# A change to a kernel

A Trainium2 kernel in Tile. Each change is traced through the code before it is run; then its result is given, and at the end why.

## The inputs

From the reference program:

~~~python
D_MODEL = 1024
BATCH = 1
SEQ = 2048
DEPTH = 1
DEC_BATCH = 8
DEC_SEQ = 8
PAST_LEN = 512
PAGE_SIZE = 128
N_META = 16
MIX_WIDTH = D_MODEL
ATTN_WIDTH = MIX_WIDTH // 2
LRU_WIDTH = MIX_WIDTH - ATTN_WIDTH
HEAD_DIM = 64
N_HEADS = ATTN_WIDTH // HEAD_DIM
LRU_BLOCKS = 8
LRU_BLOCK_W = LRU_WIDTH // LRU_BLOCKS
LRU_C = 8.0
CONV_WIDTH = 4
D_FF = 4 * D_MODEL
Q_BLOCK = 128
RMS_EPS = 1e-6
SB_BIAS_INIT = -6.0
kernel_name = "hymba_stickbreak_rglru_decode_step"
_drawn_inputs = setup_inputs
def setup_inputs(seed: int = 0) -> dict:
    key = jax.random.key(seed)
    ks = jax.random.split(key, 24)
    n_pages = PAST_LEN // PAGE_SIZE
    n_pool = (DEC_BATCH * n_pages * 5) // 4
    f32 = jnp.float32
    nrm = lambda k, s, sc: jax.random.normal(k, s, f32) * sc
    page_table = jax.random.permutation(ks[0], n_pool)[:DEC_BATCH * n_pages].reshape(DEC_BATCH, n_pages).astype(jnp.int32)
    u = jax.random.uniform(ks[1], (DEPTH, LRU_WIDTH), f32, 0.9, 0.999)
    s = u ** (1.0 / LRU_C)
    lru_lambda = jnp.log(s) - jnp.log1p(-s)
    return {
        'x_prompt': nrm(ks[2], (BATCH, SEQ, D_MODEL), 1.0),
        'x_sample': nrm(ks[3], (DEC_BATCH, DEC_SEQ, D_MODEL), 1.0),
        'cache_k': nrm(ks[4], (DEPTH, n_pool, PAGE_SIZE, N_HEADS, HEAD_DIM), 1.0),
        'cache_v': nrm(ks[5], (DEPTH, n_pool, PAGE_SIZE, N_HEADS, HEAD_DIM), 1.0),
        'state_h': nrm(ks[6], (DEPTH, DEC_BATCH, LRU_WIDTH), 0.5),
        'state_conv': nrm(ks[7], (DEPTH, DEC_BATCH, CONV_WIDTH - 1, LRU_WIDTH), 1.0),
        'page_table': page_table,
        'meta_tokens': nrm(ks[8], (N_META, D_MODEL), 1.0),
        'g_mix_pre': 1.0 + nrm(ks[9], (DEPTH, D_MODEL), 0.05),
        'g_mix_post': 1.0 + nrm(ks[10], (DEPTH, D_MODEL), 0.05),
        'g_mlp_pre': 1.0 + nrm(ks[11], (DEPTH, D_MODEL), 0.05),
        'g_mlp_post': 1.0 + nrm(ks[12], (DEPTH, D_MODEL), 0.05),
        'w_in': nrm(ks[13], (DEPTH, D_MODEL, 3 * ATTN_WIDTH + 2 * LRU_WIDTH), D_MODEL ** -0.5),
        'sb_bias': SB_BIAS_INIT + nrm(ks[23], (DEPTH, N_HEADS), 0.1),
        'conv_w': nrm(ks[14], (DEPTH, CONV_WIDTH, LRU_WIDTH), CONV_WIDTH ** -0.5),
        'conv_b': nrm(ks[15], (DEPTH, LRU_WIDTH), 0.01),
        'w_gate_a': nrm(ks[16], (DEPTH, LRU_BLOCKS, LRU_BLOCK_W, LRU_BLOCK_W), LRU_BLOCK_W ** -0.5),
        'b_gate_a': nrm(ks[17], (DEPTH, LRU_WIDTH), 0.1),
        'w_gate_x': nrm(ks[18], (DEPTH, LRU_BLOCKS, LRU_BLOCK_W, LRU_BLOCK_W), LRU_BLOCK_W ** -0.5),
        'b_gate_x': nrm(ks[19], (DEPTH, LRU_WIDTH), 0.1),
        'lru_lambda': lru_lambda,
        'w_out': nrm(ks[20], (DEPTH, MIX_WIDTH, D_MODEL), MIX_WIDTH ** -0.5),
        'w_up': nrm(ks[21], (DEPTH, D_MODEL, D_FF), D_MODEL ** -0.5),
        'w_down': nrm(ks[22], (DEPTH, D_FF, D_MODEL), D_FF ** -0.5),
    }
def setup_inputs(seed=0):
    import zlib
    import numpy as np
    out = dict(_drawn_inputs(seed))
    spreads = {}
    factors = {'sb_bias': 34.712, 'b_gate_a': 2.683, 'cache_k': 8.0, 'cache_v': 8.0}
    for name, (base, spread) in spreads.items():
        noise = np.random.default_rng([zlib.crc32(name.encode()), seed]).standard_normal(out[name].shape)
        drawn = base * np.exp(spread * noise) if base else spread * noise
        out[name] = __import__('jax').numpy.asarray(drawn.astype(out[name].dtype))
    for name, factor in factors.items():
        out[name] = (out[name] * factor).astype(out[name].dtype)
    return out
~~~

## The kernel

This version passes the check below. Parts that the changes do not touch are left out, as marked.

~~~python
import numpy as np
import concourse.bass as bass
import concourse.bacc as bacc
import concourse.tile as tile
from concourse import mybir
from concourse.bass_utils import run_bass_kernel_spmd
F32 = mybir.dt.float32
F32R = mybir.dt.float32r
BF16 = mybir.dt.bfloat16
I32 = mybir.dt.int32
AF = mybir.ActivationFunctionType
ALU = mybir.AluOpType
PSUM = bass.MemoryType.PSUM
P = 128
DM = 1024
KC = 8
NH = 8
HD = 64
NMETA = 16
SB = 512
DB = 8
DS = 8
NSAMP = DB * DS
NPAGE = 4
EPS = 1e-6
BIG = -float(2.0**100)
G0 = 1.5957691216057308
G1 = 0.07135481627159986
class Work:
    def __init__(self):
        self.now, self.debt, self.rate = 0.0, 0.0, 0.0
        self.side, self.cur, self.gen = [], None, None
# ... lines 33 to 48 left out
    def tick(self, c):
        self.now += c
        self.debt = min(self.debt + c * self.rate, 8.0)
        while self.debt > 0 and self.step():
            pass
    def burst(self, us):
        d = self.debt
        self.debt = us
        while self.debt > 0 and self.step():
            pass
        self.debt = d
# ... lines 60 to 66 left out
def _program(tc, I, O, NSB, NSC):
    nc = tc.nc
    pools = {"left": [], "right": []}
    work = Work()
# ... lines 71 to 81 left out
    def T(p, shape, dt, tag, bufs=1):
        uid[0] += 1
        return p.tile(shape, dt, name=f"{tag}_{uid[0]}", tag=tag, bufs=bufs)
    ps = pool("ps", space=PSUM)
    const = pool("const")
    wp = pool("wp")
    xp_ = pool("xp")
    att = pool("att", side="right")
# ... lines 90 to 98 left out
    for s in range(NSB):
        for ct in list(range(4, 8)) + list(range(8, 12)) + list(range(0, 4)):
            seq.append(I["w_in"][ct])
        for c in range(4):
            seq.append(I["w_in"][12 + c])
            seq.append(I["w_in"][16 + c])
    out_w = [I["w_out"][hf, kp] for hf in range(2) for kp in range(4)]
    seq += out_w
    for s in range(NSB):
        for sc in range(NSC):
            seq += [I["w_up"][sc * 8 + f] for f in range(8)]
            seq += [I["w_down"][sc, 0, kp] for kp in range(4)]
# ... lines 111 to 116 stand in the diff
            t = T(wp, [P, 1024], F32, "wraw", 2)
            nc.sync.dma_start(t, seq[n].rearrange("p a b -> p (a b)"))
            wraw[n] = t
    def w_split(n):
        if n < len(seq) and n not in wsp:
            w_load(n)
# ... lines 123 to 129 stand in the diff
        n = wpos[0]
        wpos[0] += 1
        w_split(n)
        w_load(n + 1)
        w_split(n + 1)
        w_load(n + 2)
        return wsp.pop(n)
    def gemm(ahi, alo, chunks, after_k=None):
        whi, wlo = (t.rearrange("p (k m) -> p k m", k=KC) for t in w_next())
        outs = []
        for ci, (a, b) in enumerate(chunks):
            acc = psD()
            o = acc[:, 0:b - a]
            for k in range(KC):
                nc.tensor.matmul(o, whi[:, k, :], ahi(k, a, b), start=(k == 0), stop=False)
                nc.tensor.matmul(o, whi[:, k, :], alo(k, a, b), start=False, stop=False)
                nc.tensor.matmul(o, wlo[:, k, :], ahi(k, a, b), start=False, stop=(k == KC - 1))
                if after_k is not None and ci == len(chunks) - 1:
                    after_k(k)
                if k in (2, 5, 7):
                    work.tick(0.64 * (b - a) / SB * (3 if k < 7 else 2))
            outs.append(o)
        return outs
    def gemm_nat(hi, lo, rows, sample, evac, after=None):
        accs = [psD() for _ in range(rows)]
# ... lines 155 to 161 stand in the diff
                    if j < rows:
                        h, l = hi(k, j), lo(k, j)
                        nc.tensor.matmul(accs[j], h, whi[:, kk, :], start=st, stop=False)
                        nc.tensor.matmul(accs[j], l, whi[:, kk, :], start=False, stop=False)
                        nc.tensor.matmul(accs[j], h, wlo[:, kk, :], start=False, stop=sp)
                    else:
                        h = sample(k)
                        nc.tensor.matmul(sacc, h, whi[:, kk, :], start=st, stop=False)
                        nc.tensor.matmul(sacc, h, wlo[:, kk, :], start=False, stop=sp)
                if kp == 3:
                    evac(j, accs[j] if j < rows else sacc)
                if after is not None:
                    after(kp, j)
                work.tick(1.28)
    nhalf = T(const, [P, 1], F32, "nhalf")
    nc.vector.memset(nhalf, -0.5)
    def rstd_of(parts, rows):
        ms = T(xp_, [P, 1], F32, "ms", 6)
        if len(parts) == 1:
            nc.vector.tensor_scalar(ms[:rows], parts[0], EPS, None, op0=ALU.add)
        else:
            nc.vector.scalar_tensor_tensor(ms[:rows], parts[0], EPS, parts[1], op0=ALU.add, op1=ALU.add)
        r = T(xp_, [P, 1], F32, "rstd", 6)
        nc.gpsimd.tensor_tensor(r[:rows], ms[:rows], nhalf[:rows], op=ALU.pow)
        return r
    def mean_sq(src, rows):
        junk = T(xp_, [P, DM], BF16, "junk", 1)
        ss = T(xp_, [P, 1], F32, "ss", 12)
        w = src.shape[-1]
        nc.scalar.activation(junk[:rows, 0:w], src, AF.Square, scale=1.0 / 32.0, accum_out=ss[:rows])
        return ss[:rows]
    def xsrc(s, j):
        return I["x_prompt"][(4 * s + j) * P:(4 * s + j + 1) * P, :]
    xpool = [None]
    def x_load(src, rows):
        t = T(xpool[0], [P, DM], F32, "x", 2)
        nc.sync.dma_start(t[:rows], src)
        return t
    def xpose_k(ys, k, gT, hi, lo, extra=None):
        t = psT()
        for j, y in enumerate(ys):
            nc.tensor.transpose(t[:, j * P:(j + 1) * P], y[:, k * P:(k + 1) * P], ident)
        n = len(ys) * P
        nc.scalar.activation(hi[:, 0:n], t[:, 0:n], AF.Identity, scale=gT[:, k:k + 1])
        nc.vector.scalar_tensor_tensor(lo[:, 0:n], t[:, 0:n], gT[:, k:k + 1], hi[:, 0:n].bitcast(F32),
                                       op0=ALU.mult, op1=ALU.subtract)
        if extra is not None:
            y, rows, h2, l2 = extra
            t = psT()
            nc.tensor.transpose(t[:, 0:rows], y[:rows, k * P:(k + 1) * P], ident[:rows, :rows])
            nc.scalar.activation(h2, t[:, 0:rows], AF.Identity, scale=gT[:, k:k + 1])
# ... lines 213 to 224 stand in the diff
        st = {}
        def C(shape, dt, name):
            return T(const, shape, dt, name)
        def C1(shape, dt, name):
            return T(p1, shape, dt, name)
        gt = C([P, 2, KC], F32, "gT")
        nc.sync.dma_start(gt, I["gT"])
        st["g_pre"], st["g_mlp"] = gt[:, 0], gt[:, 1]
        identb = C([P, P], BF16, "identb")
        nc.gpsimd.tensor_copy(identb, ident)
        mk = T(p1, [P, P], F32, "spad", 2)
# ... lines 236 to 253 left out
        st.update(bias=bias, nbias=nbias, brow=brow, nbrow=nbrow)
# ... lines 255 to 297 left out
        c4 = C([P, 4], F32, "c4")
        nc.vector.scalar_tensor_tensor(c4, q, 2.0, m, op0=ALU.mult, op1=ALU.add)
        cm8 = C([P, 4], F32, "cm8")
        nc.vector.tensor_scalar(cm8, c4, -8.0, None, op0=ALU.mult)
        nc.vector.tensor_scalar(c4, c4, 4.0, None, op0=ALU.mult)
# ... lines 303 to 314 left out
    W = SB + NMETA + NSAMP
    def first_norms(p1, ahi, alo):
        tiles = [(0, NMETA, I["meta_tokens"])]
# ... lines 318 to 321 left out
        for i, (col, rows, src) in enumerate(tiles):
            xt = T(xp_, [P, DM], F32, "y", 4)
# ... lines 324 to 328 left out
            for b in range(2):
                t = psT()
                tv = t[:, 0:4 * rows].rearrange("p (k r) -> p k r", k=4)
# ... lines 332 to 336 left out
    def prep(s):
        ys = []
# ... lines 339 to 345 left out
    def inproj(s, p1, K, ahi, alo):
        N = SB + (NMETA + NSAMP if s == 0 else 0)
        NP = SB + (NMETA if s == 0 else 0)
        o0 = NMETA if s == 0 else 0
        pos0 = 0 if s == 0 else NMETA + SB * s
        chunks = [(0, 296), (296, 592)] if s == 0 else [(0, SB)]
        hi_ = lambda k, a, b: ahi[:, k, a:b]
        lo_ = lambda k, a, b: alo[:, k, a:b]
        def stage(nm, d, bufs=2):
            return T(p1, [P, W], d, nm, bufs)
        for c in range(4):
            outs = gemm(hi_, lo_, chunks)
            kf, hi, lo = stage("sf", F32), stage("sh", F32R), stage("sl", F32R, 1)
            for (a, b), o in zip(chunks, outs):
                nc.scalar.copy(kf[:, a:b], o)
            nc.sync.dma_start(O["k_prompt"][c * P:(c + 1) * P, pos0:pos0 + NP], kf[:, 0:NP])
            nc.scalar.copy(hi[:, 0:NP], kf[:, 0:NP])
            nc.vector.tensor_tensor(lo[:, 0:NP], kf[:, 0:NP], hi[:, 0:NP].bitcast(F32), op=ALU.subtract)
# ... lines 364 to 400 stand in the diff
                tv = t[0:NMETA, 0:P].rearrange("p (h d) -> p h d", h=2)
                vm = T(p1, [NMETA, 2, 2, HD], F32R, "vm", 2)
                nc.scalar.copy(vm[:, :, 0, :], tv)
                nc.vector.tensor_tensor(vm[:, :, 1, :], tv, vm[:, :, 0, :].bitcast(F32), op=ALU.subtract)
                nc.sync.dma_start(vmd[:, 2 * c:2 * c + 2], vm.rearrange("p h e d -> p h (e d)").bitcast(F32))
                t = psT()
                nc.tensor.transpose(t[0:NSAMP, 0:P], vf[:, NP:N], ident)
                nc.scalar.copy(K["vns"][:, c * P:(c + 1) * P], t[0:NSAMP, 0:P])
        held = None
        for c in range(4):
            outs = gemm(hi_, lo_, chunks)
            if held is not None:
                v_rest(*held)
            vf = stage("sf", F32)
            for (a, b), o in zip(chunks, outs):
                nc.scalar.copy(vf[:, a:b], o)
            nc.sync.dma_start(O["v_prompt"][c * P:(c + 1) * P, pos0:pos0 + NP], vf[:, 0:NP])
            if s == 0:
                nc.sync.dma_start(O["v_sample"][c * P:(c + 1) * P, :], vf[:, NP:N])
            held = (c, vf)
        for c in range(4):
            outs = gemm(hi_, lo_, chunks)
            if held is not None:
                v_rest(*held)
                held = None
            hi, lo = stage("sh", F32R), stage("sl", F32R, 1)
# ... lines 427 to 437 stand in the diff
                    src = outs[1][64 * hh:64 * hh + 64, a0:a0 + NSAMP].rearrange("p (t b q) -> p t b q", t=4, b=2)
                    for bb in range(2):
# ... lines 440 to 488 stand in the diff
            else:
                nc.gpsimd.tensor_copy(xp[:, 0:3], K["convc"][:, c, :])
            for (a, b), o in zip(chunks, outs):
# ... lines 492 to 498 stand in the diff
                                               op0=ALU.mult, op1=ALU.add)
            if s == 0:
                spad = T(p1, [P, DB, DS + 3], F32, "spad", 2)
                nc.gpsimd.tensor_copy(spad[:, :, 0:3], K["sconv"][:, c])
                nc.gpsimd.tensor_copy(spad[:, :, 3:3 + DS], xp[:, 3 + NP:3 + N].rearrange("p (b t) -> p b t", b=DB))
                nc.gpsimd.tensor_copy(K["csamp"][:, c], spad[:, :, DS:DS + 3])
                xs = xc[:, NP:N].rearrange("p (b t) -> p b t", b=DB)
                nc.vector.tensor_scalar(xs, spad[:, :, 0:DS], cw[:, c, 0:1], K["cb"][:, c:c + 1], op0=ALU.mult, op1=ALU.add)
                for j in range(1, 4):
                    nc.vector.scalar_tensor_tensor(xs, spad[:, :, j:j + DS], cw[:, c, j:j + 1], xs, op0=ALU.mult, op1=ALU.add)
            nxt = None
            if c == 2 and s + 1 < NSB:
                ys = prep(s + 1)
            if c == 3 and s + 1 < NSB:
                def nxt(k):
                    if k > 0:
                        xpose_k(ys, k - 1, K["g_pre"], ahi[:, k - 1], alo[:, k - 1])
            outs = gemm(hi_, lo_, chunks, after_k=nxt)
            if nxt is not None:
                nxt(KC)
            g = T(p1, [P, W], F32, "g")
# ... lines 520 to 533 stand in the diff
            nc.sync.dma_start(O["conv_prompt"], K["convc"])
        if s == 0:
            nc.sync.dma_start(O["h_sample"], K["hsamp"])
            nc.sync.dma_start(O["conv_sample"], K["csamp"])
    WB = 9
    def chain(S, n, bias, nbias, carry):
        beta = T(att, [P, 512], F32, "beta", WB)
        keep = T(att, [P, 512], F32, "keep", 2)
        pb = T(att, [P, 513], F32, "pb", 2)
        nc.scalar.activation(keep[:, 0:n], S, AF.Sigmoid, bias=nbias, scale=-0.125)
        nc.scalar.activation(beta[:, 0:n], S, AF.Sigmoid, bias=bias, scale=0.125)
        if carry is None:
            nc.gpsimd.memset(pb[:, n:n + 1], 1.0)
            init = 1.0
        else:
            nc.gpsimd.tensor_copy(pb[:, n:n + 1], carry)
            init = carry
        kr = keep[:, 0:n][:, ::-1]
        nc.vector.tensor_tensor_scan(pb[:, 0:n][:, ::-1], kr, kr, init, op0=ALU.mult, op1=ALU.bypass)
        cn = T(att, [P, 1], F32, "carry", 12)
        nc.gpsimd.tensor_copy(cn, pb[:, 0:1])
        nc.vector.tensor_tensor(beta[:, 0:n], beta[:, 0:n], pb[:, 1:n + 1], op=ALU.mult)
        return beta, cn
    def attn(s, K):
        live = {"w": 0, "kv": 0, "kvt": 0}
        tq, vq, heads = [], [], {}
        step = [0]
# ... lines 561 to 567 stand in the diff
                heads[h] = {"q": q, "kt": kt, "carry": [None] * 4, "out": None}
            return heads.get(h)
        kvs = {}
        def kv_load(n):
            if n < len(groups) and n not in kvs:
                h, g = groups[n]
                t = T(att, [P, 1024], F32R, "kv", 3)
                if g == 0:
# ... lines 576 to 590 stand in the diff
                nc.tensor.matmul(S[:, mask:mask + P], K["identb"], K["maskb"], start=False, stop=True)
            w, H["carry"][i] = chain(S[:, 0:n], n, K["bias"][:, h:h + 1], K["nbias"][:, h:h + 1], H["carry"][i])
            live["w"] += 1
            return w
        def emit_T(it):
            t = psT()
            kn, i0 = it["kn"], it["i0"]
            for (i, w, c0) in it["parts"]:
                nc.tensor.transpose(t[0:kn, i * P:(i + 1) * P], w[:, c0:c0 + kn], ident)
            cs = slice(i0 * P, 512)
            hi = T(att, [P, SB], F32R, "wth", 3)
            lo = T(att, [P, SB], F32R, "wtl", 3)
# ... lines 603 to 606 left out
            vq.append(it)
            return 0.6 * (4 - i0) / 4
        def emit_V(it):
            H, cs, kn = it["H"], it["cs"], it["kn"]
            if it["first"]:
                H["out"] = psO()
            nc.tensor.matmul(H["out"][:, cs], it["v"], it["hi"][0:kn, cs], start=it["first"], stop=False)
            nc.tensor.matmul(H["out"][:, cs], it["v"], it["lo"][0:kn, cs], start=False, stop=it["last"])
            if it["endg"]:
                live["kv"] -= 1
            if it["top"]:
                live["kvt"] -= 1
# ... lines 619 to 632 stand in the diff
                if g == s:
                    head(h + 1) if live["kvt"] < 3 else None
                while live["kv"] > 2:
                    yield None
                kv_load(n)
                kv_load(n + 1)
# ... lines 639 to 650 stand in the diff
                        yield None
                    wtop = logits(H, h, 3, H["kt"][:, 0:P], P, 0)
                    yield 0.6
                ws = []
# ... lines 655 to 661 stand in the diff
                    ws.append(logits(H, h, i, kap, m, mask))
                    if i < 3:
                        yield 1.25 * m / 512
                tl = []
                if g == s:
                    for j in range(3):
                        vap, c0, kn = vt[4 * s + j]
                        tl.append((vap, kn, j, [(i, ws[i], c0) for i in range(j, 4)]))
                    tl.append((H["kt"][:, P:2 * P], P, 3, [(3, wtop, 0)]))
                    vap, c0, kn = vt[4 * s - 1]
                    tl.append((vap, kn, 0, [(i, ws[i], c0) for i in range(4)]))
# ... lines 673 to 683 left out
        src = s_items()
# ... lines 685 to 703 left out
    def sample_attn(K, p1):
# ... lines 705 to 713 left out
        def weights(t_):
# ... lines 715 to 724 left out
            for bb in range(2):
                b = 2 * t_ + bb
                kts = [T(att, [P, 512], F32, "beta", WB) for _ in range(4)]
                for pp in range(2):
                    kp = page(ck, b, pp)
# ... lines 730 to 743 left out
            w, _ = chain(sp, 512, K["brow"], K["nbrow"], carry)
# ... lines 745 to 747 left out
        smix = T(p1, [P, 4, NSAMP], F32, "smix")
        def values(t_):
# ... lines 750 to 765 left out
            for bb in range(2):
                b = 2 * t_ + bb
                for pp in range(2):
                    vp = page(cv, b, pp)
                    yield 0.3, 0.0
                    for e in range(2):
                        for c in range(4):
                            cs = slice(32 * c + 16 * bb, 32 * c + 16 * bb + 16)
                            nc.tensor.matmul(o[:, cs], vp[:, e, c * P:(c + 1) * P], wt[:, 2 * pp + e, cs],
                                             start=False, stop=False)
                        yield 0.3, 0.5
            nc.tensor.matmul(o[:, 0:P], K["zb"], K["zb"], start=False, stop=True)
            ov = o[:, 0:P].rearrange("p (c b h q) -> p c b h q", c=4, b=2, h=2)
            for hh in range(2):
                r = slice(64 * hh, 64 * hh + 64)
                for bb in range(2):
                    b = 2 * t_ + bb
                    nc.scalar.copy(smix[r, :, b * DS:(b + 1) * DS], ov[r, :, bb, hh, :])
            yield 0.5, 0.0
        for t_ in range(4):
# ... lines 786 to 797 stand in the diff
            self.s, self.hi, self.lo, self.px, self.K, self.gB = s, hi, lo, px, K, gB
            self.last = s == NSB - 1
            self.rows = [P] * 4 + ([NSAMP] if self.last else [])
            self.ys, self.parts, self.acc = [None] * 5, [[] for _ in range(5)], None
            self.xl = None
        def x_in(self, j):
            return xsrc(self.s, j) if j < 4 else I["x_sample"]
        def x_mid(self, j):
            return x1d[self.s][P * j:P * j + P, :] if j < 4 else x1s[:, :]
        def x_out(self, j):
# ... lines 808 to 819 stand in the diff
            sm = (lambda k: self.hi[:, k, SB:SB + P]) if self.last else None
            return hi, lo, sm
        def fold(self, o):
            t = T(self.px, [NSAMP, 512], F32, "fold", 2)
            nc.scalar.copy(t, o[NSAMP:P, :])
            nc.vector.tensor_tensor(t, o[0:NSAMP, :], t, op=ALU.add)
            return t
        def out_proj(self):
            hi, lo, sm = self.blocks()
            for hf in range(2):
                cs = slice(512 * hf, 512 * hf + 512)
                def evac(j, o):
                    rows = self.rows[j]
                    if hf == 0:
                        self.ys[j] = T(xp_, [P, DM], F32, "y", 4) if j < 4 else T(self.px, [NSAMP, DM], F32, "ysm")
                    y = self.ys[j]
# ... lines 836 to 849 stand in the diff
                extra = (self.ys[4], NSAMP, self.hi[:, k, SB:SB + NSAMP], self.lo[:, k, SB:SB + NSAMP])
            xpose_k(self.ys[:4], k, self.K["g_mlp"], self.hi[:, k, :], self.lo[:, k, :], extra)
        def up(self, pu, pacc):
            N = SB + (NSAMP if self.last else 0)
            chunks = [(0, 288), (288, 576)] if self.last else [(0, SB)]
            self.us = []
            for f in range(8):
                outs = gemm(lambda k, a, b: self.hi[:, k, a:b], lambda k, a, b: self.lo[:, k, a:b], chunks)
                uf = T(pacc, [P, SB + NSAMP], F32, "uf", 2)[:, 0:N]
                uh = T(pu, [P, SB + (2 * NSAMP if self.last else 0)], F32R, "uh", 8)
                ul = T(pu, [P, SB], F32R, "ul", 8)
# ... lines 861 to 868 left out
        def down(self, sc, hf, pacc, after=None):
            us = self.us
            hi = lambda k, j: us[k][0][:, j * P:(j + 1) * P]
            lo = lambda k, j: us[k][1][:, j * P:(j + 1) * P]
            sm = (lambda k: us[k][0][:, SB:SB + P]) if self.last else None
            cs = slice(512 * hf, 512 * hf + 512)
            if sc == 0 and hf == 0:
                self.acc = [T(pacc, [P, DM], F32, "acc", 4) for _ in range(4)]
                if self.last:
                    self.acc.append(T(self.px, [NSAMP, DM], F32, "accs"))
                self.parts = [[] for _ in range(5)]
            def evac(j, o):
                rows = self.rows[j]
                src = o if j < 4 else self.fold(o)
                acc = self.acc[j]
                if sc == 0:
                    nc.scalar.copy(acc[:rows, cs], src)
                else:
                    nc.vector.tensor_tensor(acc[:rows, cs], src, acc[:rows, cs], op=ALU.add)
                if sc == NSC - 1:
                    self.parts[j].append(mean_sq(acc[:rows, cs], rows))
                    nc.gpsimd.tensor_tensor(acc[:rows, cs], acc[:rows, cs], self.gB[1][:rows, cs], op=ALU.mult)
                    if self.last and self.xl is None:
# ... lines 892 to 905 stand in the diff
    alo = T(p1, [P, KC, W], F32R, "alo")
    first_norms(p1, ahi, alo)
    K = consts(p1)
    work.side = [("s", ("kv", 0), lambda: sample_attn(K, p1))]
    for s in range(NSB):
        work.side.append((("a", s), ("kv", s), lambda s=s: attn(s, K)))
    for s in range(NSB):
        work.rate = RATE1 if s else 0.0
        fin = inproj(s, p1, K, ahi, alo)
        work.burst(4.0)
# ... lines 916 to 919 left out
    work.rate = RATE2
    pacc = xpool[0] = pool("pacc")
# ... lines 922 to 924 left out
    def group(s):
        if s == NSB - 1:
            for i in range(NSB):
                work.need(("a", i))
            close(att, "right")
            px = pool("last", side="right")
            hi = T(px, [P, KC, SB + 2 * NSAMP], F32R, "ahi3")
            lo = T(px, [P, KC, SB + NSAMP], F32R, "alo3")
        else:
            work.need(("a", s))
            px, hi, lo = None, act2[0], act2[1]
        return Group(s, hi, lo, px, K, gB)
    act2 = None
# ... lines 938 to 950 stand in the diff
        if pu is None or cur.last:
            if pu is not None:
                close(pu)
            pu = pool(f"pu{s}")
        for sc in range(NSC):
            cur.up(pu, pacc)
# ... lines 957 to 977 stand in the diff
    T_ = SB * NSB
    A["x_prompt"] = f["x_prompt"].reshape(T_, DM)
    A["x_sample"] = f["x_sample"].reshape(NSAMP, DM)
    A["meta_tokens"] = f["meta_tokens"]
    A["cache_k"] = f["cache_k"].reshape(-1, NH * HD)
    A["cache_v"] = f["cache_v"].reshape(-1, NH * HD)
    A["page_table"] = f["page_table"]
    for n in ("g_mix_pre", "g_mix_post", "g_mlp_post"):
        A[n] = f[n].reshape(DM)
    A["gT"] = np.ascontiguousarray(np.stack([f["g_mix_pre"].reshape(KC, P).T, f["g_mlp_pre"].reshape(KC, P).T], axis=1))
    A["sb_bias"] = f["sb_bias"].reshape(NH)
# ... lines 989 to 1006 left out
    ms = np.full((P, 4, NSAMP), BIG, np.float32)
# ... lines 1008 to 1022 left out
def unlayout(r, NSB=4):
# ... lines 1024 to 1039 left out
    I = {k: nc.dram_tensor("in_" + k, a.shape, mybir.dt.from_np(a.dtype), kind="ExternalInput").ap()
         for k, a in arrays.items()}
# ... lines 1042 to 1046 left out
~~~

## The check

Each version is built for the chip and then run in the instruction-level simulator with its race detector on. The run must end, and the outputs must be finite and agree with the reference within bounds. A version can fail by a data race, a semaphore race, a deadlock, NaN or inf, wrong values, a read of memory that it has not written, or a refusal by the build. The simulator fills memory that was never written with NaN and refuses most reads of bytes that still belong to an earlier tile. Tile gives a tile its slot at its first write; tiles of one tag take their slots in the order in which the code first writes them, while other ready work may be reordered; a deadlock over slots is found when the kernel is built.

## Change 1, to the kernel above

~~~diff
--- before.py
+++ after.py
@@ -111,6 +111,7 @@
             if sc == NSC - 1 and s + 1 < NSB:
                 seq += out_w
             seq += [I["w_down"][sc, 1, kp] for kp in range(4)]
+    pool_until = 20 * NSB
     wraw, wsp, wpos = {}, {}, [0]
     def w_load(n):
         if n < len(seq) and n not in wraw:
@@ -123,7 +124,10 @@
             r = wraw.pop(n)
             hi = T(wp, [P, 1024], F32R, "whi", 2)
             lo = T(wp, [P, 1024], F32R, "wlo", 2)
-            nc.scalar.copy(hi, r)
+            if n < pool_until:
+                nc.gpsimd.tensor_scalar(hi, r, 1.0, None, op0=ALU.mult)
+            else:
+                nc.scalar.copy(hi, r)
             nc.vector.tensor_tensor(lo, r, hi.bitcast(F32), op=ALU.subtract)
             wsp[n] = (hi, lo)
     def w_next():
@@ -155,7 +159,7 @@
         sacc = psO() if sample is not None else None
         for kp in range(4):
             whi, wlo = (t.rearrange("p (k m) -> p k m", k=2) for t in w_next())
-            for j in range(rows + (sacc is not None)):
+            for j in ([rows] if sacc is not None else []) + list(range(rows)):
                 for kk in range(2):
                     k = 2 * kp + kk
                     st, sp = k == 0, k == KC - 1
@@ -213,12 +217,12 @@
             nc.vector.scalar_tensor_tensor(l2, t[:, 0:rows], gT[:, k:k + 1], h2.bitcast(F32),
                                            op0=ALU.mult, op1=ALU.subtract)
     dt = tc.dram_tile
-    qd = [dt([NH, P, 2, SB], F32, name=f"qd{s}") for s in range(NSB)]
-    kvd = [dt([NH, P, 784], F32, name="kvd0")] + [dt([NH, P, 4, 256], F32, name=f"kvd{s}") for s in range(1, NSB)]
+    qd = [dt([NH, HD, 2, SB], F32, name=f"qd{s}") for s in range(NSB)]
+    kvd = [dt([NH, P, 784 if s == 0 else 768], F32, name=f"kvd{s}") for s in range(NSB)]
     ktop = [dt([NH, P, 256], F32, name=f"ktop{s}") for s in range(NSB)]
-    md = [dt([2, P, KC, SB], F32, name=f"md{s}") for s in range(NSB)]
+    md = [dt([P, KC, SB], F32, name=f"md{s}") for s in range(NSB)]
     vmd = dt([NMETA, NH, P], F32, name="vmd")
-    msd = dt([2, P, KC, NSAMP], F32, name="msd")
+    msd = dt([P, KC, NSAMP], F32, name="msd")
     x1d = [dt([4 * P, DM], F32, name=f"x1d{s}") for s in range(NSB)]
     x1s = dt([NSAMP, DM], F32, name="x1s")
     def consts(p1):
@@ -364,37 +368,23 @@
             if s == 0:
                 nc.sync.dma_start(O["k_sample"][c * P:(c + 1) * P, :], kf[:, NP:N])
                 nc.gpsimd.tensor_copy(K["kns"][:, c, :], kf[:, NP:N])
-            for hh in range(2):
-                h = 2 * c + hh
-                for half_, t in ((0, hi), (1, lo)):
-                    r = slice(64 * half_, 64 * half_ + 64)
-                    src = t[64 * hh:64 * hh + 64, :].bitcast(F32)
-                    last = src[:, o0 + 384:o0 + 512]
-                    if s == 0:
-                        nc.sync.dma_start(kvd[0][h, r, 0:400], src[:, 0:400])
-                    else:
-                        nc.sync.dma_start(kvd[s][h, r, 1:4, 0:P], src[:, 0:384].rearrange("p (t k) -> p t k", t=3))
-                    nc.sync.dma_start(ktop[s][h, r, 0:P], last)
-                    if s + 1 < NSB:
-                        nc.sync.dma_start(kvd[s + 1][h, r, 0, 0:P], last)
+            KW = 400 if s == 0 else 384
+            for e, t in ((0, hi), (1, lo)):
+                r = slice(64 * e, 64 * e + 64)
+                nc.sync.dma_start(kvd[s][2 * c:2 * c + 2, r, 0:KW], t[:, 0:KW].bitcast(F32))
+                nc.sync.dma_start(ktop[s][2 * c:2 * c + 2, r, 0:P], t[:, o0 + 384:o0 + 512].bitcast(F32))
         def v_rest(c, vf):
             t = psT()
             for j in range(4):
                 nc.tensor.transpose(t[:, j * P:(j + 1) * P], vf[:, o0 + j * P:o0 + (j + 1) * P], ident)
-            st = T(p1, [P, 4, 2, 2, HD], F32R, "vst", 2)
-            tv = t.rearrange("p (j h d) -> p j h d", j=4, h=2)
+            st = T(p1, [P, 2, 4, 2, HD], F32R, "vst", 2)
+            tv = t.rearrange("p (j h d) -> p h j d", j=4, h=2)
             nc.scalar.copy(st[:, :, :, 0, :], tv)
             nc.vector.tensor_tensor(st[:, :, :, 1, :], tv, st[:, :, :, 0, :].bitcast(F32), op=ALU.subtract)
-            for hh in range(2):
-                h = 2 * c + hh
-                src = st[:, :, hh].rearrange("p j e d -> p j (e d)").bitcast(F32)
-                if s == 0:
-                    nc.sync.dma_start(kvd[0][h, :, 400:784].rearrange("p (j d) -> p j d", j=3), src[:, 0:3])
-                else:
-                    nc.sync.dma_start(kvd[s][h, :, 1:4, P:2 * P], src[:, 0:3])
-                nc.sync.dma_start(ktop[s][h, :, P:2 * P], src[:, 3])
-                if s + 1 < NSB:
-                    nc.sync.dma_start(kvd[s + 1][h, :, 0, P:2 * P], src[:, 3])
+            V0 = 400 if s == 0 else 384
+            st = st.rearrange("p h j e d -> p h (j e d)").bitcast(F32)
+            nc.sync.dma_start(kvd[s][2 * c:2 * c + 2, :, V0:V0 + 384].rearrange("h p d -> p h d"), st[:, :, 0:384])
+            nc.sync.dma_start(ktop[s][2 * c:2 * c + 2, :, P:2 * P].rearrange("h p d -> p h d"), st[:, :, 384:512])
             if s == 0:
                 t = psT()
                 nc.tensor.transpose(t[0:NMETA, 0:P], vf[:, 0:NMETA], ident)
@@ -427,11 +417,8 @@
             for (a, b), o in zip(chunks, outs):
                 nc.scalar.copy(hi[:, a:b], o)
                 nc.vector.tensor_tensor(lo[:, a:b], o, hi[:, a:b].bitcast(F32), op=ALU.subtract)
-            for hh in range(2):
-                for e, t in ((0, hi), (1, lo)):
-                    src = t[64 * hh:64 * hh + 64, o0:o0 + SB].bitcast(F32)
-                    for dup in range(2):
-                        nc.sync.dma_start(qd[s][2 * c + hh, 64 * dup:64 * dup + 64, e, :], src)
+            for e, t in ((0, hi), (1, lo)):
+                nc.sync.dma_start(qd[s][2 * c:2 * c + 2, :, e, :].rearrange("h p n -> (h p) n"), t[:, o0:o0 + SB].bitcast(F32))
             if s == 0:
                 a0 = NP - chunks[1][0]
                 for hh in range(2):
@@ -440,49 +427,54 @@
                         e0 = 16 * bb + 8 * hh
                         nc.scalar.copy(K["Qz"][64 * hh:64 * hh + 64, c, :, bb, e0:e0 + 8], src[:, :, bb, :])
         work.ready.add(("kv", s))
-        def lru(c, xc, gt):
-            r = T(p1, [P, W], F32, "r")[:, 0:N]
-            ii = T(p1, [P, W], F32, "ii")[:, 0:N]
+        rs, iis, gts = [], [], []
+        def gates(c, xc):
+            r = T(p1, [P, W], F32, "r", 2)[:, 0:N]
+            ii = T(p1, [P, W], F32, "ii", 2)[:, 0:N]
             for gi, dst, bv in ((1, ii, "bx"), (0, r, "ba")):
                 for (a, b) in chunks:
                     o = psD()
                     nc.tensor.matmul(o[:, 0:b - a], K["gw"][:, gi, c, :], xc[:, a:b], start=True, stop=True)
                     nc.scalar.activation(dst[:, a:b], o[:, 0:b - a], AF.Sigmoid, bias=K[bv][:, c:c + 1])
-            a_ = T(p1, [P, W], F32, "a")[:, 0:N]
-            b_ = T(p1, [P, W], F32, "g")[:, 0:N]
-            nc.scalar.activation(b_, r, AF.Tanh, scale=K["c4"][:, c:c + 1])
-            nc.scalar.activation(a_, r, AF.Exp, scale=K["cm8"][:, c:c + 1])
-            nc.scalar.activation(b_, b_, AF.Sqrt)
-            nc.vector.scalar_tensor_tensor(b_, a_, 1.0, b_, op0=ALU.add, op1=ALU.mult)
             nc.gpsimd.tensor_tensor(ii, ii, xc[:, 0:N], op=ALU.mult)
-            nc.vector.tensor_tensor(b_, b_, ii, op=ALU.mult)
-            if s == 0:
-                av = a_[:, NP:N].rearrange("p (b t) -> p b t", b=DB)
-                bv = b_[:, NP:N].rearrange("p (b t) -> p b t", b=DB)
-                tm = T(p1, [P, DB], F32, "tm", 2)
-                nc.gpsimd.tensor_tensor(tm, av[:, :, 0], K["h0"][:, c], op=ALU.mult)
-                nc.gpsimd.tensor_tensor(bv[:, :, 0], bv[:, :, 0], tm, op=ALU.add)
-                nc.gpsimd.memset(av[:, :, 0], 0.0)
-            hs = r
-            nc.vector.tensor_tensor_scan(hs, a_, b_, 0.0 if s == 0 else K["hcar"][:, c:c + 1], op0=ALU.mult, op1=ALU.add)
-            nc.gpsimd.tensor_copy(K["hcar"][:, c:c + 1], hs[:, NP - 1:NP])
-            if s == 0:
-                nc.gpsimd.tensor_copy(K["hsamp"][:, c], hs[:, NP:N].rearrange("p (b t) -> p b t", b=DB)[:, :, DS - 1])
-            nc.vector.tensor_tensor(gt, hs, gt, op=ALU.mult)
-            hi, lo = stage("sh", F32R), stage("sl", F32R, 1)
-            nc.scalar.copy(hi[:, o0:N], gt[:, o0:N])
-            nc.vector.tensor_tensor(lo[:, o0:N], gt[:, o0:N], hi[:, o0:N].bitcast(F32), op=ALU.subtract)
-            for e, t in ((0, hi), (1, lo)):
-                nc.sync.dma_start(md[s][e, :, 4 + c, :], t[:, o0:o0 + SB].bitcast(F32))
+            rs.append(r)
+            iis.append(ii)
+            work.tick(1.5)
+        def recur(cs):
+            bs = {c: T(p1, [P, W], F32, "b", 2)[:, 0:N] for c in cs}
+            for c in cs:
+                nc.scalar.activation(bs[c], rs[c], AF.Tanh, scale=K["c4"][:, c:c + 1])
+                nc.scalar.activation(rs[c], rs[c], AF.Exp, scale=K["cm8"][:, c:c + 1])
+            for c in cs:
+                nc.scalar.activation(bs[c], bs[c], AF.Sqrt)
+            for c in cs:
+                a_, b_, hs, gt = rs[c], bs[c], iis[c], gts[c]
+                nc.vector.scalar_tensor_tensor(b_, a_, 1.0, b_, op0=ALU.add, op1=ALU.mult)
+                nc.vector.tensor_tensor(b_, b_, iis[c], op=ALU.mult)
                 if s == 0:
-                    nc.sync.dma_start(msd[e, :, 4 + c, :], t[:, NP:N].bitcast(F32))
-            work.tick(1.5)
+                    av = a_[:, NP:N].rearrange("p (b t) -> p b t", b=DB)
+                    bv = b_[:, NP:N].rearrange("p (b t) -> p b t", b=DB)
+                    tm = T(p1, [P, DB], F32, "tm", 2)
+                    nc.gpsimd.tensor_tensor(tm, av[:, :, 0], K["h0"][:, c], op=ALU.mult)
+                    nc.gpsimd.tensor_tensor(bv[:, :, 0], bv[:, :, 0], tm, op=ALU.add)
+                    nc.gpsimd.memset(av[:, :, 0], 0.0)
+                nc.vector.tensor_tensor_scan(hs, a_, b_, 0.0 if s == 0 else K["hcar"][:, c:c + 1],
+                                             op0=ALU.mult, op1=ALU.add)
+                nc.gpsimd.tensor_copy(K["hcar"][:, c:c + 1], hs[:, NP - 1:NP])
+                if s == 0:
+                    nc.gpsimd.tensor_copy(K["hsamp"][:, c], hs[:, NP:N].rearrange("p (b t) -> p b t", b=DB)[:, :, DS - 1])
+                nc.gpsimd.tensor_tensor(gt, hs, gt, op=ALU.mult)
+                nc.sync.dma_start(md[s][:, 4 + c, :], gt[:, o0:o0 + SB])
+                if s == 0:
+                    nc.sync.dma_start(msd[:, 4 + c, :], gt[:, NP:N])
         held = None
         ys = None
         for c in range(4):
             outs = gemm(hi_, lo_, chunks)
             if held is not None:
-                lru(*held)
+                gates(*held)
+            if c == 2:
+                recur((0, 1))
             xp = T(p1, [P, 3 + W], F32, "xp")
             if s == 0:
                 nc.gpsimd.memset(xp[:, 0:3], 0.0)
@@ -492,7 +484,7 @@
                 nc.scalar.copy(xp[:, 3 + a:3 + b], o)
             nc.gpsimd.tensor_copy(K["convc"][:, c, :], xp[:, NP:NP + 3])
             cw = K["cw"]
-            xc = T(p1, [P, W], F32, "xc", 2)
+            xc = T(p1, [P, W], F32, "xc", 1)
             nc.vector.tensor_scalar(xc[:, 0:NP], xp[:, 0:NP], cw[:, c, 0:1], K["cb"][:, c:c + 1], op0=ALU.mult, op1=ALU.add)
             for j in range(1, 4):
                 nc.vector.scalar_tensor_tensor(xc[:, 0:NP], xp[:, j:j + NP], cw[:, c, j:j + 1], xc[:, 0:NP],
@@ -520,14 +512,18 @@
             for (a, b), o in zip(chunks, outs):
                 nc.scalar.copy(g[:, a:b], o)
             g = g[:, 0:N]
-            gt = T(p1, [P, W], F32, "gt")[:, 0:N]
+            gt = T(p1, [P, W], F32, "gt", 2)[:, 0:N]
             nc.gpsimd.tensor_tensor(gt, g, g, op=ALU.mult)
             nc.gpsimd.tensor_scalar(gt, gt, G1, G0, op0=ALU.mult, op1=ALU.add)
             nc.gpsimd.tensor_tensor(gt, gt, g, op=ALU.mult)
             nc.scalar.activation(gt, gt, AF.Sigmoid)
             nc.gpsimd.tensor_tensor(gt, gt, g, op=ALU.mult)
-            held = (c, xc, gt)
-        return lambda: lru(*held)
+            gts.append(gt)
+            held = (c, xc)
+        def finish():
+            gates(*held)
+            recur((2, 3))
+        return finish
     def lru_outputs(s, K):
         if s == NSB - 1:
             nc.sync.dma_start(O["h_prompt"], K["hcar"])
@@ -561,7 +557,8 @@
         def head(h):
             if h < NH and h not in heads:
                 q = T(att, [P, 2, SB], F32R, "q", 2)
-                nc.gpsimd.dma_start(q, qd[s][h])
+                nc.gpsimd.dma_start(q.rearrange("p e n -> p (e n)"),
+                                    qd[s][h].rearrange("p e n -> p (e n)").unsqueeze(0).to_broadcast([2, HD, 2 * SB]))
                 kt = T(att, [P, 256], F32R, "kvt", 3)
                 nc.gpsimd.dma_start(kt, ktop[s][h])
                 live["kvt"] += 1
@@ -576,15 +573,15 @@
                     nc.gpsimd.dma_start(t[:, 0:784], kvd[0][h])
                     nc.gpsimd.dma_start(t[0:NMETA, 784:784 + P], vmd[:, h])
                 else:
-                    nc.gpsimd.dma_start(t, kvd[g][h].rearrange("p t k -> p (t k)"))
+                    tv = t.rearrange("p (e k) -> p e k", e=2)
+                    nc.gpsimd.dma_start(tv[:, :, 0:P], ktop[g - 1][h].rearrange("p (e k) -> p e k", e=2))
+                    nc.gpsimd.dma_start(tv[:, :, P:512], kvd[g][h].rearrange("p (e k) -> p e k", e=2))
                 kvs[n] = t
                 live["kv"] += 1
         groups = [(h, g) for h in range(NH) for g in range(s, -1, -1)]
         def logits(H, h, i, kap, n, mask):
             S = psT()
             o = S[:, 0:n]
-            if len(kap.shape) == 3:
-                o = o.rearrange("p (t k) -> p t k", k=P)
             for e in range(2):
                 nc.tensor.matmul(o, H["q"][:, e, i * P:(i + 1) * P], kap, start=(e == 0), stop=(e == 1 and mask is None))
             if mask is not None:
@@ -619,14 +616,9 @@
             if it["last"]:
                 out, h = H["out"], it["h"]
                 of = T(att, [P, SB], F32, "keep", 2)[0:64]
-                oo = T(att, [P, SB], F32R, "pb", 2)
-                oh, ol = oo[0:64], oo[64:128]
                 nc.scalar.copy(of, out[64:128, :])
                 nc.vector.tensor_tensor(of, out[0:64, :], of, op=ALU.add)
-                nc.scalar.copy(oh, of)
-                nc.vector.tensor_tensor(ol, of, oh.bitcast(F32), op=ALU.subtract)
-                for e, t in ((0, oh), (1, ol)):
-                    nc.sync.dma_start(md[s][e, 64 * (h % 2):64 * (h % 2) + 64, h // 2, :], t.bitcast(F32))
+                nc.sync.dma_start(md[s][64 * (h % 2):64 * (h % 2) + 64, h // 2, :], of)
         def s_items():
             for n, (h, g) in enumerate(groups):
                 H = head(h)
@@ -639,12 +631,10 @@
                 head(h)
                 kvt = kvs.pop(n)
                 if g == 0:
-                    k4 = None
                     vt = {j: (kvt[:, 400 + P * j:528 + P * j], NMETA + P * j, P) for j in range(3)}
                     vt[-1] = (kvt[0:NMETA, 784:784 + P], 0, NMETA)
                 else:
-                    k4 = kvt.rearrange("p (t k) -> p t k", t=4)
-                    vt = {4 * g - 1 + j: (k4[:, j, P:2 * P], P * j, P) for j in range(4)}
+                    vt = {4 * g - 1 + j: (kvt[:, 512 + P * j:640 + P * j], P * j, P) for j in range(4)}
                 wtop = None
                 if g == s:
                     while live["w"] >= WB:
@@ -655,7 +645,7 @@
                 for i in range(4):
                     nt = (min(i, 2) + 2) if g == s else 4
                     m = nt * P - (P - NMETA if g == 0 else 0)
-                    kap = kvt[:, 0:m] if g == 0 else k4[:, 0:nt, 0:P]
+                    kap = kvt[:, 0:m]
                     mask = m - P if (g == s and i < 3) else None
                     while live["w"] >= WB:
                         yield None
@@ -786,12 +776,7 @@
             yield from weights(t_)
             yield 1.0, 0.0
             yield from values(t_)
-        sm = T(p1, [P, 2, 4, NSAMP], F32R, "smhl")
-        smh, sml = sm[:, 0], sm[:, 1]
-        nc.scalar.copy(smh, smix)
-        nc.vector.tensor_tensor(sml, smix, smh.bitcast(F32), op=ALU.subtract)
-        for e, t in ((0, smh), (1, sml)):
-            nc.sync.dma_start(msd[e, :, 0:4, :], t.bitcast(F32))
+        nc.sync.dma_start(msd[:, 0:4, :], smix)
         yield 1.0, 0.0
     class Group:
         def __init__(self, s, hi, lo, px, K, gB):
@@ -808,12 +793,21 @@
             r = (4 * self.s + j) * P
             return O["y_prompt"][r:r + P, :] if j < 4 else O["y_sample"]
         def load(self):
-            for k in range(KC):
-                nc.gpsimd.dma_start(self.hi[:, k, 0:SB], md[self.s][0, :, k, :])
-                nc.gpsimd.dma_start(self.lo[:, k, 0:SB], md[self.s][1, :, k, :])
-                if self.last:
-                    nc.gpsimd.dma_start(self.hi[:, k, SB:SB + NSAMP], msd[0, :, k, :])
-                    nc.gpsimd.dma_start(self.hi[:, k, SB + NSAMP:SB + 2 * NSAMP], msd[1, :, k, :])
+            parts = [(md[self.s][:, k:k + 2, :], [P, 2, SB], self.hi[:, k:k + 2, 0:SB], self.lo[:, k:k + 2, 0:SB])
+                     for k in range(0, KC, 2)]
+            if self.last:
+                parts.append((msd, [P, KC, NSAMP], self.hi[:, :, SB:SB + NSAMP], self.hi[:, :, SB + NSAMP:SB + 2 * NSAMP]))
+            flying = []
+            for src, shape, hi, lo in parts + [(None,) * 4] * 2:
+                if len(flying) == 2 or (src is None and flying):
+                    t, h, l = flying.pop(0)
+                    nc.scalar.copy(h, t)
+                    nc.vector.tensor_tensor(l, t, h.bitcast(F32), op=ALU.subtract)
+                if src is not None:
+                    t = T(xpool[0], shape, F32, "x", 2)
+                    nc.sync.dma_start(t, src)
+                    flying.append((t, hi, lo))
+                yield
         def blocks(self):
             hi = lambda k, j: self.hi[:, k, j * P:(j + 1) * P]
             lo = lambda k, j: self.lo[:, k, j * P:(j + 1) * P]
@@ -836,14 +830,15 @@
                     src = o if j < 4 else self.fold(o)
                     self.parts[j].append(mean_sq(src, rows))
                     nc.vector.tensor_tensor(y[:rows, cs], src, self.gB[0][:rows, cs], op=ALU.mult)
-                    if hf == 1:
-                        xt = x_load(self.x_in(j), rows)
-                        r = rstd_of(self.parts[j], rows)
-                        nc.vector.scalar_tensor_tensor(xt[:rows], y[:rows], r[:rows], xt[:rows], op0=ALU.mult, op1=ALU.add)
-                        nc.sync.dma_start(self.x_mid(j), xt[:rows])
-                        r = rstd_of([mean_sq(xt[:rows, :], rows)], rows)
-                        nc.vector.tensor_scalar(y[:rows], xt[:rows], r[:rows], None, op0=ALU.mult)
                 gemm_nat(hi, lo, 4, sm, evac)
+            for j in ([4] if self.last else []) + list(range(4)):
+                rows, y = self.rows[j], self.ys[j]
+                xt = x_load(self.x_in(j), rows)
+                r = rstd_of(self.parts[j], rows)
+                nc.vector.scalar_tensor_tensor(xt[:rows], y[:rows], r[:rows], xt[:rows], op0=ALU.mult, op1=ALU.add)
+                nc.sync.dma_start(self.x_mid(j), xt[:rows])
+                r = rstd_of([mean_sq(xt[:rows, :], rows)], rows)
+                nc.vector.tensor_scalar(y[:rows], xt[:rows], r[:rows], None, op0=ALU.mult)
         def xpose(self, k):
             extra = None
             if self.last:
@@ -892,14 +887,20 @@
                         self.xl = T(self.px, [P, 5, DM], F32, "ahi3")
                         for i, n in enumerate(self.rows):
                             nc.sync.dma_start(self.xl[:n, i, :], self.x_mid(i))
-                    if hf == 1:
-                        xt = self.xl[:, j, :] if self.last else x_load(self.x_mid(j), rows)
-                        r = rstd_of(self.parts[j], rows)
-                        for q in ((0, 512), (512, DM)) if self.last else ((0, DM),):
-                            nc.vector.scalar_tensor_tensor(xt[:rows, q[0]:q[1]], acc[:rows, q[0]:q[1]], r[:rows],
-                                                           xt[:rows, q[0]:q[1]], op0=ALU.mult, op1=ALU.add)
-                        nc.sync.dma_start(self.x_out(j), xt[:rows])
+                    if hf == 1 and self.last:
+                        finish(j)
+            def finish(j):
+                rows, acc = self.rows[j], self.acc[j]
+                xt = self.xl[:, j, :] if self.last else x_load(self.x_mid(j), rows)
+                r = rstd_of(self.parts[j], rows)
+                for q in ((0, 512), (512, DM)) if self.last else ((0, DM),):
+                    nc.vector.scalar_tensor_tensor(xt[:rows, q[0]:q[1]], acc[:rows, q[0]:q[1]], r[:rows],
+                                                   xt[:rows, q[0]:q[1]], op0=ALU.mult, op1=ALU.add)
+                nc.sync.dma_start(self.x_out(j), xt[:rows])
             gemm_nat(hi, lo, 4, sm, evac, after)
+            if sc == NSC - 1 and hf == 1 and not self.last:
+                for j in range(4):
+                    finish(j)
     w_load(0)
     p1 = pool("p1")
     ahi = T(p1, [P, KC, W], F32R, "ahi")
@@ -938,13 +939,13 @@
     if NSB > 1:
         act2 = [T(pacc, [P, KC, SB], F32R, n) for n in ("ahi2", "alo2")]
     cur = group(0)
-    cur.load()
-    work.burst(12.0)
+    for _ in cur.load():
+        work.burst(3.0)
     cur.out_proj()
-    work.burst(25.0)
+    work.burst(BURST)
     for k in range(KC):
         cur.xpose(k)
-        work.burst(1.0)
+        work.burst(0.5)
     pu = None
     for s in range(NSB):
         nxt = None
@@ -957,21 +958,24 @@
             end = sc == NSC - 1
             if end and s + 1 < NSB:
                 nxt = group(s + 1)
-                nxt.load()
-            cur.down(sc, 0, pacc)
+                ld = nxt.load()
+                def during(kp, j, ld=ld):
+                    if kp == 0 and j < 2 or (4 * kp + j) % 2 == 1:
+                        next(ld, None)
+            cur.down(sc, 0, pacc, during if nxt is not None else None)
             if nxt is not None:
                 nxt.out_proj()
             after = None
             if nxt is not None:
                 def after(kp, j, nxt=nxt):
-                    if kp >= 2:
-                        nxt.xpose(4 * (kp - 2) + j)
+                    for k in {(2, 2): (0,), (2, 3): (1,), (3, 0): (2,), (3, 1): (3,), (3, 2): (4, 5), (3, 3): (6, 7)}.get((kp, j), ()):
+                        nxt.xpose(k)
             cur.down(sc, 1, pacc, after)
         cur = nxt
     for side in ("right", "left"):
         while pools[side]:
             close(pools[side][-1][0], side)
-RATE1, RATE2 = 0.6, 0.46
+RATE1, RATE2, BURST = 0.4, 0.55, 12.0
 def layout(inputs, NSB=4, NSC=4):
     f = {k: np.ascontiguousarray(v) for k, v in inputs.items()}
     A = {}
~~~

### Trace

1. Hunks in order.
- `pool_until`, `w_split`: for n < 80 the F32R `whi` is written by GpSimd `tensor_scalar`.
- `gemm_nat`: the sample row (`sacc`, psO) goes first.
- DRAM tiles: `qd` [8,64,2,512], `kvd` [8,128,784 or 768], `md` [128,8,512], `msd` [128,8,64].
- K stores: two heads per DMA, no copy into `kvd[s+1]`.
- `v_rest`: `vst` becomes [P,h,j,e,d]; V at `V0`.
- Q store: once, not duplicated.
- `lru` splits into `gates` and `recur`; tags r, ii, gt, b have 2 slots; fp32 goes to `md`, `msd`.
- `xc` bufs 2 to 1; `finish` closure.
- `head`: broadcast load of q.
- `kv_load`: from `ktop[g-1]` and `kvd[g]`.
- `logits`, `emit_V`, `s_items`: 2-D `kap`, new `vt`, `of` stored unsplit.
- Sample attention: `smix` stored unsplit.
- `load`: generator, tag "x" (2 slots), split on chip.
- `out_proj` and `down`: epilogues moved after `gemm_nat`.
- Main loop: `during`, new `after` map, new rates.

2. GpSimd split. Operands `r` and `hi` are SBUF, so the ban on PSUM is respected. 20 weights per s gives 80, the in-projection only. Its GpSimd neighbours are ordered through tile dependencies. Is a float32r output legal on GpSimd? The Trainium skill does not say; this stays open.

3. K store. Destination `kvd[s][2c:2c+2, r, 0:KW]` is [2,64,KW]; source is [128,KW]. Element order: (hh, row) = partition 64·hh+row, as the old `t[64*hh:64*hh+64]`. Counts agree: 128·400 for s=0, 128·384 otherwise. `ktop` takes columns o0+384..o0+512, i.e. 400..528 = NP for s=0, inside `hi[:, 0:NP]`. Whether the builder takes unequal ranks is not shown.

4. V store. `st` flattened per head is (j e d) = 4·128 = 512; j=0..2 are columns 0:384, j=3 is 384:512. s=0: 400..784; s>0: 384..768. Both fit exactly. `tv` is a PSUM read with three free dims, and it is the only PSUM input of the `tensor_tensor`.

5. `kv_load`, g>0. `tv` is [128,2,512]. `ktop[g-1][h]` splits into K(0:128), V(128:256), landing at t columns 0:128 and 512:640. `kvd[g][h]` splits at 384: K to 128:512, V to 640:1024. All 1024 columns are written. `kap = kvt[:, 0:m]` with m up to 512 is previous top plus three tiles, the old order. `vt` j=0: 512:640 (tile 4g−1); j=3: 896:1024. `ktop[g-1]` was written in `inproj(g-1)`, before ("kv", s) is ready. The F32 to F32R cast stays on the GpSimd queue, where the Trainium skill, "DMA: Bandwidth & Descriptors", requires casts. The layout matches.

6. Q. `qd[s][2c:2c+2,:,e,:]` merged "(h p)": h stride 64·1024 = 64 × p stride, mergeable; row 64·hh+d. The load repeats the [64,1024] source twice over 128 partitions. The same page allows a repeating source and notes that a leading broadcast of 2 confines the DMA to 2 engines; descriptors stay in the hundreds, far under any limit. Slower, correct.

7. LRU slots, one s. c=1: `gates(0)` writes ii0, r0. c=2: `gates(1)` writes ii1, r1; `recur((0,1))` takes b0, b1 and uses `gts[0]`, `gts[1]`, both appended by then. c=3: `gates(2)` needs the slots of r0, ii0, whose last readers are in `recur((0,1))`, earlier in code. gt2 is first written late in c=2, after `recur` stored gt0; gt3 follows gt1. `finish`: `gates(3)`, `recur((2,3))`. `rs[c]` indices match append order. Next s starts with fresh lists and waits on accesses from `fin`, whose call is in left-out lines 916 to 919. No cycle over these tags.

8. `xc` with one slot: xc(c) is written after `gates(c-1)`, whose `tensor_tensor(ii, ii, xc)` is its last reader; `recur` never reads `xc`. Tag "g" is now released at the gelu. Safe.

9. `recur` values. Tanh reads `rs[c]` into `bs[c]` before Exp overwrites `rs[c]` in place; Tile orders that write after the read. `b_ *= iis[c]` precedes the scan that writes `hs = iis[c]`; scan inputs `a_`, `b_` differ from its output. The formula is unchanged. `md[s][:,4+c,:]` gets columns o0..o0+512.

10. SBUF in `p1`, W = 592, 2368 B per tile: r, ii, gt +1 each, b +2, a −1, xc −1: +3 tiles, about 7 KiB; `smhl` −2048 B. Net near +5 KiB. The total cannot be formed from the printed lines.

11. Writers of `md`: attention writes k = h//2, rows 64(h%2); LRU writes k=4..7. `msd`: `smix` k=0..3, LRU k=4..7. All bytes read by `load` are covered, and `group` calls `work.need` first. `xpool[0]` is set before `group(0)`.

12. `load`, four parts. Next 1 loads p0; 2 loads p1; 3 splits p0 then loads p2 into its slot; 4 splits p1, loads p3; 5 and 6 split p2, p3. Six calls; seven with the sample part. `during` fires at (0,0), (0,1), (0,3), (1,1), (1,3), (2,1), (2,3), (3,1), (3,3): nine calls, since `cur` is never last there and j is 0..3. Complete. Shapes [P,2,512] are 4096 B as "x"; [P,8,64] is 2048 B. `down(sc,0)` with a non-last group uses no other "x".

13. Can `load` overwrite `act2` early? Its last readers are the `up` matmuls of sc = NSC−1, earlier in code; `down` reads `us`. Tile orders the writes after them. `during` is passed only when `nxt` exists, which is only the final sc, because `nxt = None` resets per s.

14. Sample row first. At kp=3, `evac(4, sacc)` runs first, `fold` then writes "ysm" or "accs". In the last `down`, hf=0, `self.xl` is loaded on that first evac; it reuses tag "ahi3", whose readers (`up`) are earlier. Unchanged in substance.

15. Small tags. "ss" has 12 slots. In `nxt.out_proj`, live: 4 from `cur.down(…,0)` plus up to 10 new parts for the last group = 14 > 12? Count: the order is hf=0 j=4,0,1,2,3 (5), hf=1 j=4,0,1,2,3 (5). Formerly the epilogue of j ran inside hf=1 and freed two parts each time: peak 4+5+1+1 = 11. Now no part is read until both `gemm_nat` calls end.

16. Follow it for s = NSB−2 = 2, `nxt` last. `cur.down(NSC-1, 0)` appends 4 "ss" tiles to `cur.parts`; they are read only in `finish(j)` after `cur.down(sc,1)`. `nxt.out_proj` writes 5 at hf=0 (total 9), then j=4, 0, 1 at hf=1 (total 12). j=2 needs a 13th. Tiles of a tag are first written in code order, but other ready work may move ahead. The epilogue for j=4 needs both parts of j=4 (tiles 5 and 10), `y4`, an "x" slot, and "ms": all available without tile 13. `rstd_of(self.parts[4])` reads and releases two slots, which tiles 13 and 14 take. So step 15's count does not block: the traced-later `ms` op can be scheduled first.

17. Continue. The epilogue's own `mean_sq` tiles come after 14. With 12 held, `rstd_of` for j=0 and j=1 free four more; "ms" and "rstd" (6 slots) are written in order j=4 first, second, j=0… The second `ms` of j=4 needs ss tile 15; slots are full after 13, 14 (4 + 8 parts of j=0..3 = 12). Freeing needs the first `ms` of j=0, which by tag order follows the second `ms` of j=4. That waits on tile 15, which waits on a free slot. The 4 `cur.parts` are freed by `ms` tiles later still. A cycle.

18. Check the count: after releasing j=4's pair, live are 4 (cur) + 2×4 (j=0..3) = 12. Tile 15 has no slot; every release runs through a later "ms" tile. For non-last `nxt`: 4+8 = 12, the first `ms` of j=0 frees two, and it proceeds. Only s=2 jams.

19. `after` map covers k=0..7 once; `finish` for non-last groups follows with "ss" 4+4. Fine.

20. Weighing: the "ss"/"ms" slot cycle at the last group's `out_proj` follows from printed lines on every schedule and is found at build. The GpSimd F32R output, unequal-rank DMAs and SBUF growth are possible earlier refusals only. Forecast: deadlock.

Verdict before the run: it deadlocks (chance of passing: 12 in 100).

### Result

The version deadlocked.

~~~text
DeadlockException: Deadlock detected!
Tile x_5472_23021 (needed by I-23022, InstDMACopy from kernel.py::202) is waiting for a slot of tag 'x' of pool 'pacc' (bufs=2); all of that tag's slots are held by x_5458_22989, x_5465_23005.
Tile ss_5462_22998 (needed by I-22999, InstActivation from kernel.py::195) is waiting for a slot of tag 'ss' of pool 'xp' (bufs=12); all of that tag's slots are held by ss_5390_22620, ss_5392_22631, ss_5394_22642, ss_5396_22653, ss_5420_22789, ss_5423_22800, ss_5426_22811, ss_5429_22822, ss_5451_22956, ss_5453_22966, ss_5455_22976, ss_5457_22986.
Tile ahi3_5934_26473 (needed by I-26478, InstDMACopy from kernel.py::889) is waiting for a slot of tag 'ahi3' of pool 'last' (bufs=1); all of that tag's slots are held by ahi3_5366_22490.
Tile whi_5510_23185 (needed by I-23187, InstTensorCopy from kernel.py::130) is waiting for a slot of tag 'whi' of pool 'wp' (bufs=2); all of that tag's slots are held by whi_5500_23103, whi_5503_23133.
Tile wraw_5547_23341 (needed by I-23342, InstDMACopy from kernel.py::119) is waiting for a slot of tag 'wraw' of pool 'wp' (bufs=2); all of that tag's slots are held by wraw_5505_23137, wraw_5512_23189.
If the tiles on a line above must be live at the same time, raise bufs= for their tag or give some of them another tag.
  line 1047, in kernel: with tile.TileContext(nc) as tc:
~~~

## Trying a fix

Steps 17 and 18 found this. In the message, `ss_5462` of pool `xp` finds all 12 `ss` slots held, and `x_5472` waits behind it. Of `ss`, 14 tiles precede `ss_5462`. Depth 14 holds them all, and j=4's first `ms` then frees two.

~~~diff
--- before.py
+++ after.py
@@ -191,5 +191,5 @@
     def mean_sq(src, rows):
         junk = T(xp_, [P, DM], BF16, "junk", 1)
-        ss = T(xp_, [P, 1], F32, "ss", 12)
+        ss = T(xp_, [P, 1], F32, "ss", 14)
         w = src.shape[-1]
         nc.scalar.activation(junk[:rows, 0:w], src, AF.Square, scale=1.0 / 32.0, accum_out=ss[:rows])
~~~

Before the epilogue at most 4 + 10 `ss` tiles live. The first `ms` of j=4 reads its pair, so its full-row `mean_sq` gets a slot and both `x` tiles move on; later rows free two before taking one. Two small slots add little to `xp`. The `x` and `ahi3` waits should follow from this one. Race checks, values and the final group's schedule remain unproven, so success is likely but not sure. Chance of passing: 77 in 100.

The patched version passed the check.

The run bears out the count: with 14 slots of "ss" the build finishes and the simulator's check passes; the patched version was not run on a chip. The patch cures the fault for the check, adds no order and gives up two small slots of space but no part of the change. The full-row `mean_sq` could instead have had a tag of its own; that was not run. The change's other hunks were not tested alone.

## Why change 1 failed

The deciding rule comes from the check's description, not a skill page: tiles of one tag are first written in code order, and a wait for a slot that no instruction can free is found at build. So a reader that would free slots does not help once its own output tile stands, by tag order, behind a tile that waits on the blocked one: here the first `ms` of j=0 stands behind the second `ms` of j=4, which reads `ss_5462`. Before the change each row's epilogue ran under `if hf == 1:` inside `evac` and freed its pair before the next row's part was written, so 12 slots sufficed.

On a chip. The build stops while the instructions are being ordered, so no program exists and nothing reaches a chip.

The trace in hindsight. Steps 16 and 18 decided it, with the end of step 17.

Step 15, "peak 4+5+1+1 = 11": false. `rstd_of` frees two parts before the epilogue's `mean_sq` writes, so the old need was 4+5+1 = 10.

Step 17, "`rstd_of` for j=0 and j=1 free four more": false. They free none before the jam; all eight parts are still held, as the end of the step concludes.

Step 14, "`fold` then writes "ysm" or "accs"": false. `fold` writes a tile of tag "fold", and `evac` writes "ysm" or "accs" from it. Step 1, "`out_proj` and `down`: epilogues moved after `gemm_nat`": false for `down` of the last group, where `evac` still calls `finish(j)`. Neither touches the verdict.

The doubts of steps 2, 3 and 10 (GpSimd F32R output, unequal-rank DMAs, SBUF growth) were no faults for the check: the patched version keeps those lines, and build and simulator accept them, which settles nothing about the chip. Step 7 rested on left-out lines for `fin`; step 10 had no total. The patched version leaves "ms" and "rstd" at 6 slots, so their depth was not the shortage.

To carry over. When an epilogue that consumes small per-row tiles is moved out of a loop to after it, recount that tag's live tiles against `bufs` on the trip that holds the most, here the one with the extra row, including tiles held over from an interleaved group. Then check whether the instructions that would free slots are queued, by tag order, behind one that needs a new slot.
